# A change to a kernel

A Trainium2 kernel in Tile. Each change is traced through the code before it is run; then its result is given, and at the end why.

## The inputs

From the reference program:

~~~python
D_MODEL = 1024
BATCH = 1
SEQ = 256
DEPTH = 2
GRID_W = 64
CTX_LEN = 256
N_EVEN = (DEPTH + 1) // 2
N_ODD = DEPTH // 2
EPS = 1e-6
ADA_CHUNKS = 6
H_A = 8
Q_LORA = 256
KV_LORA = 128
NOPE_DIM = 64
ROPE_DIM = 32
QK_DIM = NOPE_DIM + ROPE_DIM
V_DIM = 64
ROPE_BASE = 10000.0
Q_BLOCK = 128
H_R = 8
DK_R = 64
DV_R = 64
RET_CHUNK = 128
RET_W = H_R * DK_R
MLA_IN = Q_LORA + KV_LORA + ROPE_DIM
IN_WIDTH = MLA_IN + 4 * RET_W
MIX_W = H_A * V_DIM + H_R * DV_R
S5_GROUP = 16
S5_GROUPS = D_MODEL // S5_GROUP
S5_STATE = 64
S5_CHUNK = 128
DT_MIN = 1e-3
DT_MAX = 1e-1
D_FF = 4 * D_MODEL
D_MIX = D_MODEL
POOL_WIDTH = D_MIX // 4
POOL_WINDOWS = (2, 4, 8, 16)
POOL_GROUP_DIM = POOL_WIDTH // len(POOL_WINDOWS)
NSA_WIDTH = D_MIX - POOL_WIDTH
N_Q_HEADS = 8
HEAD_DIM = NSA_WIDTH // N_Q_HEADS
N_KV_GROUPS = 2
HEADS_PER_GROUP = N_Q_HEADS // N_KV_GROUPS
KV_WIDTH = N_KV_GROUPS * HEAD_DIM
N_BRANCHES = 3
CMP_STRIDE = 16
CMP_BLOCK = 2 * CMP_STRIDE
SLC_BLOCK = 64
N_SELECT = 16
def setup_inputs(seed=0):
    out = dict(first_inputs(seed))
    for name, value in second_inputs(seed + 1).items():
        if name != "x":
            out[name + "_2"] = value
    return out
def setup_inputs(seed=0):
    import zlib
    import numpy as np
    out = dict(_drawn_inputs(seed))
    spreads = {}
    factors = {'norm1_g': 8.0,
     'norm2_g': 4.368,
     'mla_q_norm_g': 8.0,
     'mla_kv_norm_g': 8.0,
     'mla_qn_g': 8.0,
     'mla_kn_g': 8.0,
     's5_a_re_f': 64.0,
     's5_a_im_f': 40.112,
     's5_b_re_f': 53.896,
     's5_b_im_f': 58.088,
     's5_c_re_f': 54.288,
     's5_c_im_f': 56.384,
     's5_log_dt_f': 48.032,
     's5_a_re_b': 64.0,
     's5_a_im_b': 41.16,
     's5_b_re_b': 56.808,
     's5_b_im_b': 58.104,
     's5_c_re_b': 57.0,
     's5_c_im_b': 57.68,
     's5_log_dt_b': 48.416,
     'pool_scale_2': 22.99,
     'cmp_pos_k_2': 64.0,
     'cmp_pos_v_2': 41.588,
     'ln1_b_2': 3.453,
     'b_gate_2': 2.973,
     'cmp_k_w1_2': 3.662,
     'cmp_k_w2_2': 3.771}
    for name, (base, spread) in spreads.items():
        noise = np.random.default_rng([zlib.crc32(name.encode()), seed]).standard_normal(out[name].shape)
        drawn = base * np.exp(spread * noise) if base else spread * noise
        out[name] = jnp.asarray(drawn.astype(out[name].dtype))
    for name, factor in factors.items():
        out[name] = (out[name] * factor).astype(out[name].dtype)
    return out
~~~

## The kernel

This version passes the check below. Parts that the changes do not touch are left out, as marked.

~~~python
import math
from contextlib import ExitStack
import numpy as np
import concourse.bass as bass
import concourse.tile as tile
from concourse import mybir
F32 = mybir.dt.float32
F32R = mybir.dt.float32r
BF16 = mybir.dt.bfloat16
I32 = mybir.dt.int32
AF = mybir.ActivationFunctionType
OP = mybir.AluOpType
# ... lines 13 to 16 left out
S = 256
# ... lines 18 to 62 left out
class Vec:
    def __init__(self):
        self.cols, self.off, self.n = [], {}, 0
    def add(self, name, a):
# ... lines 67 to 72 left out
        self.cols.append(a)
# ... lines 74 to 76 left out
def _consts():
# ... lines 78 to 97 left out
    c.add("dd", d)
# ... lines 99 to 218 left out
    def add(n, a, b=None):
# ... lines 220 to 252 left out
class K:
    def __init__(s, tc, A, out, voff, coff, ctx, dbg=None):
        s.tc, s.nc, s.A, s.out, s.dbg = tc, tc.nc, A, out, dbg or {}
        s.voff, s.coff = voff, coff
        e = ctx.enter_context
        s.ctx = ctx
        s.const = e(tc.tile_pool(name="const", bufs=1))
        s.wraw = e(tc.tile_pool(name="wraw", bufs=4))
        s.whi = e(tc.tile_pool(name="whi", bufs=4))
        s.wlo = e(tc.tile_pool(name="wlo", bufs=4))
        s.sm = e(tc.tile_pool(name="sm", bufs=2))
        s.pp = e(tc.tile_pool(name="pp", bufs=8, space=PSUM))
        s.res = e(tc.tile_pool(name="res", bufs=1, side="right"))
# ... lines 266 to 271 left out
    def ps(s, shape=(128, 512)):
        return s.pp.tile(list(shape), F32, name="ps", tag="ps")
# ... lines 274 to 276 left out
    def mm(s, out, lhsT, rhs, start=True, stop=True):
        s.last = s.nc.tensor.matmul(out, lhsT, rhs, start=start, stop=stop)
        if s.hold:
            s.after(s.hold, s.last)
            s.hold = None
# ... lines 282 to 288 left out
    def v(s, name):
        o, n = s.voff[name]
        return s.vec[:, o:o + n]
# ... lines 292 to 296 left out
        raw = s.wraw.tile([128, UC], F32, name="raw", tag="raw")
# ... lines 298 to 300 left out
        for _ in range(n):
# ... lines 302 to 305 left out
        raw, w = s.raws.pop(i)
# ... lines 307 to 331 left out
    def fmul(s, ps, name, u, x, nk=KT, m=128):
        hi, lo = s.unit(name, u)
        for k in range(nk):
            o = slice(k * m, (k + 1) * m)
            s.mm3(ps, (hi[:, o], lo[:, o]), x[k], k == 0, k == nk - 1)
    def fmulg(s, outs, x, nk=KT, m=128, early=0):
# ... lines 338 to 340 left out
        for k in range(early):
            o = slice(k * m, (k + 1) * m)
            for (ps, _, _), (hi, lo) in zip(outs, w):
                s.mm3(ps, (hi[:, o], lo[:, o]), x[k], k == 0, k == nk - 1)
        for k in range(early, nk):
            o = slice(k * m, (k + 1) * m)
# ... lines 347 to 349 left out
        for (ps, _, _), (hi, _) in zip(outs, w):
            for k in range(early, nk):
                s.mm(ps, hi[:, k * m:(k + 1) * m], x[k][1], False, k == nk - 1)
    def raw_begin(s, units, g, cols, es=None):
        nc = s.nc
        s.exr = ExitStack()
        if es:
            s.exr.callback(es.close)
        xrp = s.exr.enter_context(s.tc.tile_pool(name="xr", bufs=1, side="right"))
        hi, lo = (xrp.tile([128, KT, S + 2], F32R, name="xr" + n) for n in "hl")
        for j, (c, f) in enumerate(cols):
            nc.scalar.activation(hi[:, :, S + j], c, AF.Copy, scale=f)
# ... lines 362 to 364 left out
        s.raw = []
        s.rawg = s.raw_mul(units)
    def raw_add(s, k, v):
        hi, lo, g = s.xr
        s.nc.scalar.activation(hi[:, k, 0:S], v, AF.Copy, scale=g[:, k:k + 1])
        s.nc.vector.scalar_tensor_tensor(lo[:, k, 0:S], in0=v, scalar=g[:, k:k + 1], in1=hi[:, k, 0:S],
                                         op0=OP.mult, op1=OP.subtract)
    def raw_mul(s, units):
        hi, lo, _ = s.xr
        for i in range(0, len(units), 2):
            w = [s.unit(*u) for u in units[i:i + 2]]
            ps = [s.ps([128, S + 2]) for _ in w]
            for k in range(KT):
                if i == 0 and k == KT - 1:
                    s.n_pool = POOL_UNITS
                for z, (a, b) in zip(ps, w):
                    o = slice(k * 128, (k + 1) * 128)
# ... lines 382 to 385 left out
        for _ in range(n if s.xr else 0):
# ... lines 387 to 395 left out
        V = nc.vector
# ... lines 397 to 403 left out
        V.scalar_tensor_tensor(qd(t), in0=n[0], scalar=c[:, 0:1], in1=qd(ps[:, 0:S]), op0=OP.mult, op1=OP.add)
        V.tensor_tensor(qd(t), qd(t), n[1], op=OP.mult)
# ... lines 406 to 417 left out
    def setup(s):
        nc = s.nc
        s.vec = s.const.tile(list(s.A["vec"].shape), F32, name="vec")
        o, _ = s.voff["lg"]
# ... lines 422 to 430 left out
        V = nc.vector
# ... lines 432 to 442 left out
        for hp in range(4):
            for a in range(2):
                nc.gpsimd.memset(s.selh[64 * a:64 * a + 64, hp, 2 * hp + a:24:8], 1.0)
# ... lines 446 to 454 left out
        for i in range(6):
            g, j = divmod(i, 3)
# ... lines 457 to 460 left out
    def ada_begin(s):
# ... lines 462 to 466 left out
        nc.scalar.activation(th, cT, AF.Tanh, scale=0.5)
# ... lines 468 to 476 left out
        ps = s.ps()
# ... lines 478 to 497 left out
    def ada_load(s, q):
        w = [s.r2(F32) for _ in range(KT)]
# ... lines 500 to 503 left out
        ps = s.ps([128, 128])
# ... lines 505 to 509 left out
    def ada_quarter(s, q, ps):
# ... lines 511 to 516 left out
        d = slice(2 * q, 2 * q + 2)
# ... lines 518 to 526 left out
    def colsum(s, out, sq, q, start, stop, rows=128, w=None):
# ... lines 528 to 537 left out
        ps = s.ps() if out is None else out
# ... lines 539 to 552 left out
        ps = s.ps()
# ... lines 554 to 562 left out
                sq = s.sq.tile([128, T2], F32, name="sq", tag="sq")
# ... lines 564 to 571 left out
    def modnorm_steps(s, mk, x, bc, halves, gs, sh, mt=None):
        nc = s.nc
        for k in range(KT):
            h, lw = mk(), mk()
            t = (mt or mk)(F32)
            for c0, c1, m in halves:
                nc.vector.scalar_tensor_tensor(t[:, c0:c1], in0=x[:, k, c0:c1], scalar=gs[:, k, m:m + 1],
                                               in1=bc[:, c0:c1], op0=OP.mult, op1=OP.mult)
                nc.scalar.activation(h[:, c0:c1], t[:, c0:c1], AF.Identity, bias=sh[:, k, m:m + 1])
            def low(k=k, h=h, lw=lw, t=t):
                for c0, c1, m in halves:
                    s.low = nc.vector.scalar_tensor_tensor(lw[:, c0:c1], in0=t[:, c0:c1], scalar=sh[:, k, m:m + 1],
                                                           in1=h[:, c0:c1], op0=OP.add, op1=OP.subtract)
# ... lines 585 to 587 left out
        for _, low in out:
            low()
        return [o for o, _ in out]
    def modnorm_raw(s, mk, x, st):
        nc = s.nc
        _, _, g = s.xr
# ... lines 594 to 598 left out
        out = [(mk(), mk()) for _ in range(KT)]
        def apply():
            for k, (h, w) in enumerate(out):
                t = s.sq.tile([128, S], F32, name="lt", tag="lt", bufs=4)
                nc.vector.scalar_tensor_tensor(t, in0=x[:, k, 0:S], scalar=g[:, k:k + 1], in1=bc[:, 0:S],
                                               op0=OP.mult, op1=OP.mult)
                nc.scalar.activation(h, t, AF.Identity, bias=sh[:, k:k + 1])
                nc.vector.scalar_tensor_tensor(w, in0=t, scalar=sh[:, k:k + 1], in1=h, op0=OP.add, op1=OP.subtract)
                yield
        s.lng = apply()
        return out
    def split(s, src, h, lw):
        s.nc.scalar.copy(h, src)
        s.nc.vector.tensor_tensor(lw, src, h, op=OP.subtract)
        return h, lw
    def layer0(s):
        nc, tc = s.nc, s.tc
        x = s.x0 = s.res.tile([128, KT, T2], F32, name="x0")
        for k in range(0, KT, 2):
            nc.sync.dma_start(x[:, k:k + 2], s.A["xT"][:, k:k + 2])
# ... lines 619 to 625 stand in the diff
            s.cst = {}
            s.l0_proj(es, mx, x, H2)
            ohl = s.l0_attn(mx)
            m = s.mod[0]
            st = s.ps([128, 128])
            s.wout0(ohl, range(4, KT))
            sa = s.r2(F32)
            for d in range(KT):
                if d < WO0:
                    ps = s.wo[d][1]
                else:
                    ps = s.ps()
                    s.fmul(ps, "wout", d, ohl)
                for c0, c1, mm_ in H2:
                    nc.vector.scalar_tensor_tensor(x[:, d, c0:c1], in0=ps[:, c0:c1],
                                                   scalar=m[:, 2, d, mm_:mm_ + 1], in1=x[:, d, c0:c1],
                                                   op0=OP.mult, op1=OP.add)
                sq = s.sq.tile([128, T2], F32, name="sq", tag="sq") if d else sa
                nc.scalar.activation(sq, x[:, d], AF.Square)
                s.colacc(st, sq, 128, d, (sa, sa))
            s.dump("xm0", x)
        with ExitStack() as es:
            s.mlp(0, x, T2, H2, s.fill0(es), st)
        s.dump("x0", x)
    def ret_decay(s, mx):
        nc = s.nc
        V = nc.vector
        lg, y, w, z = (s.sm.tile([128, 16], F32, name="lg" + n) for n in "abcd")
        nc.scalar.activation(y, s.v("lg"), AF.Exp, scale=math.log(2.0))
        s.after(s.q0, V.tensor_scalar(w, y, -1.0, 1.0, op0=OP.mult, op1=OP.add))
        V.tensor_scalar(lg, w, -1.0, 1.0, op0=OP.mult, op1=OP.add)
        V.tensor_scalar(z, lg, 0.0, None, op0=OP.is_equal)
        V.tensor_tensor(lg, lg, z, op=OP.add)
        V.reciprocal(lg, lg)
        nc.scalar.activation(w, w, AF.Ln)
        V.tensor_tensor(w, w, z, op=OP.subtract)
        V.tensor_tensor(lg, lg, w, op=OP.mult)
        s.lg = mx.tile([128, 3, 16], F32, name="lgv")
# ... lines 664 to 666 left out
    def l0_proj(s, es, mx, x, halves):
        nc, tc = s.nc, s.tc
        V = nc.vector
# ... lines 670 to 673 left out
        wq.append(s.ada_load(1))
# ... lines 675 to 678 left out
        bc = s.rms_bcast(x, T2, pre=lambda: qs.append(s.ada_product(wq[0])))
        bs = s.r2(F32)
# ... lines 681 to 683 left out
        norm = s.modnorm_steps(s.r2, x, bs, halves, gs, s.mod[0][:, 0])
# ... lines 685 to 687 left out
        def quarter(q):
            s.ada_quarter(q, qs.pop() if q == 0 else s.ada_product(wq[q]))
            d = slice(2 * q, 2 * q + 2)
            V.scalar_tensor_tensor(gs[:, d], in0=s.mod[0][:, 1, d], scalar=1.0,
                                   in1=gv[:, d].unsqueeze(2).to_broadcast([128, 2, 2]), op0=OP.add, op1=OP.mult)
            for _ in range(2):
                hl, low = next(norm)
                low()
                h.append(hl)
        quarter(0)
        s.q0 = s.low
        for q in range(4):
# ... lines 700 to 702 left out
            for k in range(2):
# ... lines 704 to 706 left out
                o = slice(k * 512, (k + 1) * 512)
# ... lines 708 to 712 left out
                o = slice(kk * 128, (kk + 1) * 128)
                for z, (a, b) in zip(pz, wz):
                    s.mm3(z, (a[:, o], b[:, o]), h[kk], kk == 0, kk == 7)
        for n in ("mc", "ms", "rc", "rs", "dd"):
            o, w = s.coff[n]
            s.cst[n] = mx.tile([128, w], F32, name="c_" + n)
            nc.sync.dma_start(s.cst[n], s.A["cst"][:, o:o + w])
        rc, rs = s.c("rc"), s.c("rs")
        zc = [s.r2(F32) for _ in range(3)]
        s.kr = s.r2(F32)
        R = slice(64, 96)
# ... lines 724 to 738 left out
            sq = s.sq.tile([128, T2], F32, name="sq", tag="sq")
            nc.scalar.activation(sq, zc[i], AF.Square)
            s.colsum(st[i // 2], sq, 128, i != 1, i >= 1)
        sq = s.sq.tile([128, T2], F32, name="sq", tag="sq")
        nc.scalar.activation(sq[R], s.kr[R], AF.Square)
        s.colsum(kst, sq[R], 128, True, False, w=s.sel8[R])
        vv = mx.tile([128, 2, 128], F32, name="cv", tag="cv", bufs=1)
        V.tensor_scalar(vv[:, 0], st[0], 1.0 / 256, EPS, op0=OP.mult, op1=OP.add)
        V.tensor_scalar(vv[:, 1], st[1], 1.0 / 128, EPS, op0=OP.mult, op1=OP.add)
        rr = s.rsqrt(vv, [128, 2, 128], "c", pool=mx)
        r3 = s.parts(mx, rr, [128, 2, 128])
        V.tensor_scalar(s.kr[R], s.kr[R], kg[R, 0:1], None, op0=OP.mult)
        t = s.sq.tile([128, S], F32, name="shf", tag="shf")
        V.stream_shuffle(t[R], s.kr[R, 0:S], SWAP)
        V.tensor_tensor(t[R], t[R], ms[R], op=OP.mult)
        V.tensor_tensor(s.kr[R, 0:S], s.kr[R, 0:S], mc[R], op=OP.mult)
        V.tensor_tensor(s.kr[R, 0:S], s.kr[R, 0:S], t[R], op=OP.add)
        s.rv = []
        for t in range(4):
            mu = s.sm.tile([128, 8], F32, name="rvm", tag="rvm")
            p3 = pv[t].rearrange("p (h e) -> p h e", h=8)
            V.tensor_reduce(mu, p3, axis=AX.X, op=OP.add)
            V.tensor_scalar(mu, mu, 1.0 / 64, None, op0=OP.mult)
            rv = s.r2(F32)
            V.tensor_tensor(rv.rearrange("p (h e) -> p h e", h=8), p3,
                            mu.unsqueeze(2).to_broadcast([128, 8, 64]), op=OP.subtract)
            s.rv.append(rv)
        s.ret_decay(mx)
        s.s5_prologue()
        slab = es.enter_context(tc.tile_pool(name="slabq", bufs=9))
        s.rq, s.rk, s.sg = [], [], []
        for i in range(4, 12):
            ps = s.ps()
            s.fmul(ps, "win", i, h)
            f = 1.0 if i % 2 == 0 else 0.125
            dst = s.r2(F32)
            (s.rq if i % 2 == 0 else s.rk).append(dst)
            nc.scalar.activation(dst, ps, AF.Copy, scale=f)
            sh = s.sq.tile([128, S], F32, name="shf", tag="shf")
            V.stream_shuffle(sh, dst[:, 0:S], SWAP)
            nc.gpsimd.tensor_tensor(sh, sh, rs, op=OP.mult)
            V.tensor_tensor(dst[:, 0:S], dst[:, 0:S], rc, op=OP.mult)
            V.tensor_tensor(dst[:, 0:S], dst[:, 0:S], sh, op=OP.add)
            if i == 5:
                bq = s.colbcast3(r3[:, 0])
                bk = s.colbcast3(r3[:, 1])
                zs = []
                for n in range(3):
                    g = s.v("qng")[:, n:n + 1] if n < 2 else s.v("kvng")
                    V.scalar_tensor_tensor(zc[n], in0=zc[n], scalar=g, in1=(bk if n == 2 else bq),
                                           op0=OP.mult, op1=OP.mult)
                    zs.append(s.split(zc[n], s.r2(), s.r2()))
        uq = [s.unit("wuq", k) for k in range(2)]
        s.ka = []
        qst = s.ps([128, 128])
        s.qa = [slab.tile([128, T2], F32, name="slabq", tag="slabq") for _ in range(8)]
        def turn(q):
            t = s.sq.tile([128, S], F32, name="shf", tag="shf")
# ... lines 797 to 800 left out
        for i in range(6):
            g, j = divmod(i, 3)
            ps = s.ps()
            o = slice(i * 128, (i + 1) * 128)
# ... lines 805 to 807 left out
            sq = s.sq.tile([128, T2], F32, name="sq", tag="sq")
            nc.scalar.activation(sq, ps, AF.Square)
            V.tensor_scalar(q[:96], ps[:96], qg[:96, 0:1], None, op0=OP.mult)
            nc.scalar.activation(q4[32 * j:32 * j + 32], ps[96:128], AF.Copy, scale=qg[96:128, 1 + j:2 + j])
# ... lines 812 to 816 left out
        for hp in range(4):
            ps = s.ps()
            o = slice(hp * 128, (hp + 1) * 128)
            s.mm3(ps, (kh[:, o], kl[:, o]), zs[2], True, True)
            sq = s.sq.tile([128, T2], F32, name="sq", tag="sq")
            nc.scalar.activation(sq, ps, AF.Square)
            for a in range(2):
                k_ = s.r2(F32)
                s.ka.append(k_)
                r = slice(64 * a, 64 * a + 64)
                V.tensor_scalar(k_[:64], ps[r], kg[r, a:a + 1], None, op0=OP.mult)
                nc.gpsimd.tensor_copy(k_[R], s.kr[R])
            s.colsum(kst, sq, 128, False, hp == 3, w=s.selh[:, hp])
        s.va = []
        for t in range(4):
# ... lines 832 to 836 left out
            va = s.r2(F32)
            nc.scalar.copy(va, ps)
            s.va.append(va)
        vv = mx.tile([128, 2, 128], F32, name="cv", tag="cv", bufs=1)
        V.tensor_scalar(vv[:, 0], kst, 1.0 / 96, EPS, op0=OP.mult, op1=OP.add)
        V.tensor_scalar(vv[:, 1], qst, 1.0 / 96, EPS, op0=OP.mult, op1=OP.add)
        rr = s.rsqrt(vv, [128, 2, 128], "c", pool=mx)
        def gates(ts):
            for t in ts:
                ps = s.ps()
                s.fmul(ps, "win", 12 + t, h)
                th = s.sq.tile([128, T2], F32, name="hn", tag="hn")
                nc.scalar.activation(th, ps, AF.Tanh, scale=0.5)
                sg = s.r2(F32) if t < 3 else slab.tile([128, T2], F32, name="slabq", tag="slabq")
                V.scalar_tensor_tensor(sg, in0=th, scalar=1.0, in1=ps, op0=OP.add, op1=OP.mult)
                s.sg.append(sg)
        gates(range(2))
        pt = s.ps([128, 4, 32])
        nc.tensor.transpose(pt.rearrange("p j h -> p (j h)"), rr[:, 1], s.ident)
        s.rqs = mx.tile([128, 4, 8], F32, name="rqs")
        V.tensor_scalar(s.rqs, pt[:, :, 0:8], 96.0 ** -0.5, None, op0=OP.mult)
        r3 = s.parts(mx, rr[:, 0], [128, 128])
        for t in (2, 3):
            for hd in range(4 * t - 8, 4 * t - 4):
                bc = s.colbcast3(r3, hd, 96)
                V.tensor_tensor(s.ka[hd][:96], s.ka[hd][:96], bc[:96], op=OP.mult)
            gates((t,))
    def wout0(s, ohl, ks):
        for k in ks:
            o = slice(k * 128, k * 128 + 128)
            for (hi, lo), ps in s.wo:
                s.mm3(ps, (hi[:, o], lo[:, o]), ohl[k], k == 0, k == KT - 1)
    def l0_attn(s, mx):
        nc, tc = s.nc, s.tc
# ... lines 871 to 905 stand in the diff
                for a in range(2):
                    h = 2 * hp + a
                    sw, n = sws.pop((h, jt))
                    s.mm(po[64 * a:64 * a + 64, :n], s.rv[jt][:, h * 64:(h + 1) * 64], sw[:, :n], q == 0, q == 3)
            sq = s.sq.tile([128, T2], F32, name="sq", tag="sq")
            nc.scalar.activation(sq, po, AF.Square)
            V.tensor_tensor(s.sg[hp], po, s.sg[hp], op=OP.mult)
            s.colsum(st, sq, 128, hp == 0, hp == 3, w=s.selh[:, hp])
        def mla_score(h, t):
            n, k0 = (T2, 0) if t < 2 else (S, S)
            ps = s.ps()
            s.mm(ps[:, :n], s.qa[h][:96, t * 128:(t + 1) * 128], s.ka[h][:96, k0:k0 + n])
            m = s.sm.tile([128, 4], F32, name="mxv", bufs=6)
            V.tensor_reduce(m[:, 0:1], ps[:, :n], axis=AX.X, op=OP.max)
            rc_ = s.rqs[:, t, h:h + 1]
            V.tensor_scalar(m[:, 1:2], m[:, 0:1], rc_, -1.0, op0=OP.mult, op1=OP.mult)
            pe = s.r2(F32)
            nc.scalar.activation(pe[:, :n], ps[:, :n], AF.Exp, bias=m[:, 1:2], scale=rc_, accum_out=m[:, 2:3])
            V.reciprocal(m[:, 3:4], m[:, 2:3])
            V.tensor_scalar(pe[:, :n], pe[:, :n], m[:, 3:4], None, op0=OP.mult)
            sc[h, t] = pe, n
        def mla_tr(h, t):
            pe, n = sc.pop((h, t))
            nj = n // 128
            if t in (0, 2):
                pts[h, t // 2] = [s.r2(F32) for _ in range(nj // 2)]
            ptp = s.ps([128, 4, 128])
            for j in range(nj):
                nc.tensor.transpose(ptp[:, j], pe[:, j * 128:(j + 1) * 128], s.ident)
            i0 = (t % 2) * 128
            for i, p in enumerate(pts[h, t // 2]):
                cp = V.tensor_copy if i else nc.scalar.copy
                cp(p.rearrange("p (j i) -> p j i", j=2)[:, :, i0:i0 + 128], ptp[:, 2 * i:2 * i + 2])
        def mla_pv(hp):
            po = s.ps()
            for g, js in ((0, range(4)), (1, (2, 3))):
                for q, j in enumerate(js):
                    for a in range(2):
                        h = 2 * hp + a
                        p = pts[h, g][q // 2][:, (q % 2) * S:(q % 2) * S + S]
                        s.mm(po[64 * a:64 * a + 64, g * S:(g + 1) * S], s.va[j][:, h * 64:(h + 1) * 64], p,
                             q == 0, q == len(js) - 1)
            ohl[hp] = s.split(po, s.r2(), s.r2())
        items = [(h, t) for h in range(8) for t in range(4)]
# ... lines 950 to 963 stand in the diff
            j = i - LAG - 2
            if 0 <= j < len(items) and j % 8 == 7:
                ret_pv(j // 8)
                mla_pv(j // 8)
            if i % 2:
                next(ada, None)
        for _ in ada:
            pass
        vv = s.sm.tile([128, 128], F32, name="nv", tag="nv", bufs=1)
        V.tensor_scalar(vv, st, 1.0 / 64, EPS, op0=OP.mult, op1=OP.add)
        rr = s.parts(mx, s.rsqrt(vv, [128, 128], "n128"), [128, 128])
        s.wo = [(s.unit("wout", d), s.ps()) for d in range(WO0)]
        s.wout0(ohl, range(4))
        for hp in range(4):
            bc = s.ps()
            for j in range(4):
                for a in range(2):
                    h = 2 * hp + a
                    s.mm(bc[64 * a:64 * a + 64, j * 128:(j + 1) * 128],
                         s.oh3[:, j, h:h + 1].to_broadcast([128, 64]), rr)
            V.scalar_tensor_tensor(s.sg[hp], in0=s.sg[hp], scalar=0.5, in1=bc, op0=OP.mult, op1=OP.mult)
            ohl[4 + hp] = s.split(s.sg[hp], s.r2(), s.r2())
        return ohl
    def mlp(s, l, x, T, halves, fill=iter(()), st=None):
        nc, tc = s.nc, s.tc
        m = s.mod[l]
        with ExitStack() as es:
            s.sq = es.enter_context(tc.tile_pool(name="sqm", bufs=2))
            s.xrp = es.enter_context(tc.tile_pool(name="xrm", bufs=1)) if l else None
            hb = es.enter_context(tc.tile_pool(name="hid", bufs=5 if l == 0 else 32))
            eh = ExitStack()
            hp = eh.enter_context(tc.tile_pool(name="hm", bufs=16))
            mk = lambda: hp.tile([128, T], F32R, name="hm", tag="hm")
# ... lines 997 to 1004 left out
            for c in range(32 // nf):
                hid = []
                for f in range(nf):
# ... lines 1008 to 1016 left out
                    elif l == 0 and c == 0 and f < 2:
                        if f == 0:
                            first = [s.ps() for _ in range(2)]
                            s.fmulg([(z[:, :T], f"m1_{l}", i) for i, z in enumerate(first)], h)
# ... lines 1021 to 1024 left out
                    r = s.sq.tile([128, T], F32, name="sq", tag="sq")
                    nc.scalar.activation(r[:, :T], ps[:, :T], AF.Relu, bias=cb)
                    q = s.sq.tile([128, T], F32, name="hn", tag="hn")
# ... lines 1028 to 1030 left out
                    hid.append(s.split(q[:, :T], a, b))
                if c == 32 // nf - 1:
# ... lines 1033 to 1035 left out
                    if l:
                        s.xp = s.ctx.enter_context(tc.tile_pool(name="xp", bufs=1, side="right"))
                        s.xs = []
                    else:
# ... lines 1040 to 1042 left out
                        s.s5cp = s.s5g.enter_context(tc.tile_pool(name="s5cp", bufs=8, side="right"))
                        s.s5cs = {}
                if l == 0:
                    if c == 7:
                        s.oq = es.enter_context(tc.tile_pool(name="oq", bufs=1))
                    prep = s.s5_prep(x, c == 7)
                    for d in range(0, KT, 2):
# ... lines 1050 to 1060 left out
                        for i, f in at:
                            o = (i * 4 + f) * 128
                            s.mm3(ps[i][:, :T], (hi[:, o:o + 128], lo[:, o:o + 128]), hid[f], f == 0, f == nf - 1)
                            if f == nf - 1:
                                for c0, c1, mi in halves:
                                    nc.vector.scalar_tensor_tensor(x[:, d + i, c0:c1], in0=ps[i][:, c0:c1],
                                                                   scalar=m[:, 5, d + i, mi:mi + 1],
                                                                   in1=x[:, d + i, c0:c1], op0=OP.mult, op1=OP.add)
# ... lines 1069 to 1071 left out
                for d in range(KT if l else 0):
# ... lines 1073 to 1078 left out
                    for c0, c1, mi in halves:
                        nc.vector.scalar_tensor_tensor(x[:, d, c0:c1], in0=ps[:, c0:c1], scalar=m[:, 5, d, mi:mi + 1],
                                                       in1=x[:, d, c0:c1], op0=OP.mult, op1=OP.add)
                    nc.gpsimd.tensor_scalar(x[:, d, S:T2], x[:, d, 0:S], ALPHA, None, op0=OP.mult)
                    s.xs.append(s.split(x[:, d, 0:S], *(s.xp.tile([128, S], F32R, name=f"x{n}{d}", tag=f"x{n}{d}")
# ... lines 1084 to 1087 left out
    def fill0(s, es):
        yield from s.s5_tables(es)
    def s5_prologue(s):
        nc, tc = s.nc, s.tc
        V = nc.vector
# ... lines 1093 to 1098 left out
        with tc.tile_pool(name="s5p", bufs=1) as tp:
# ... lines 1100 to 1111 left out
            nc.scalar.activation(dt, s.v("sdt"), AF.Exp)
            s.after(s.q0, V.tensor_tensor(zr, dt, are, op=OP.mult))
            tt(zi, dt, aim, OP.mult)
            nc.scalar.activation(th, zr, AF.Tanh, scale=0.5)
            nc.scalar.activation(b, zr, AF.Exp)
# ... lines 1117 to 1126 left out
            nc.scalar.activation(hs, zi, AF.Sin, scale=0.5)
# ... lines 1128 to 1194 left out
            f, w = slice(0, 64), slice(64, 128)
# ... lines 1196 to 1203 left out
    def s5_tables(s, es):
# ... lines 1205 to 1210 left out
        tp = e2.enter_context(tc.tile_pool(name="s5t", bufs=1, side="right"))
        tp2 = e2.enter_context(tc.tile_pool(name="s5u", bufs=1, side="right"))
        V = nc.vector
# ... lines 1214 to 1227 left out
        def rotations(u):
            us = slice(8 * u, 8 * u + 8)
# ... lines 1230 to 1232 left out
            for k in range(6):
                n = 1 << k
                t1 = tp2.tile([128, 2, 8, n], F32, name="t1", tag="t1")
                t2 = tp2.tile([128, 2, 8, n], F32, name="t2", tag="t2")
                sh = [128, 2, 8, n]
                tt(t1, R[:, :, :, 0:n], un[:, k, 0, us].unsqueeze(1).unsqueeze(3).to_broadcast(sh), OP.mult)
                tt(t2, R[:, ::-1, :, 0:n], un[:, k, 1:3, us].unsqueeze(3).to_broadcast(sh), OP.mult)
                tt(R[:, :, :, n:2 * n], t1, t2, OP.add)
            nc.sync.dma_start(s.s5r[u].rearrange("p c g n -> p (c g n)"), R.rearrange("p c g n -> p (c g n)"))
        def elementwise(u, f):
            if f == 0:
# ... lines 1244 to 1247 left out
                bb = tp2.tile([128, 2, 8, 32], F32, name="bb", bufs=2)
                G.memset(bb, 0.0)
                cw = tp2.tile([128, 2, 8, 9, 16], F32, name="cw", bufs=2)
                live[u] = [bt, ct, bb, cw, {}]
            bt, ct, bb, cw, ws = live[u]
            gs = slice(4 * f, 4 * f + 4)
            us = slice(8 * u + 4 * f, 8 * u + 4 * f + 4)
# ... lines 1255 to 1257 left out
            br, bi = bb[:, 0, gs, 0:16], bb[:, 1, gs, 0:16]
# ... lines 1259 to 1278 left out
            t1 = tp2.tile(S4, F32, name="t1", tag="t1")
            t2 = tp2.tile(S4, F32, name="t2", tag="t2")
            wr = tp2.tile(S4, F32, name="wr", bufs=2)
            wi = tp2.tile(S4, F32, name="wi", bufs=2)
            tt(t1, pb(0), bb_(br), OP.mult)
            tt(t2, pb(1), bb_(bi), OP.mult)
            tt(wr, t1, t2, OP.subtract)
            tt(t1, pb(0), bb_(bi), OP.mult)
            tt(t2, pb(1), bb_(br), OP.mult)
            tt(wi, t1, t2, OP.add)
            ws[f] = wr, wi
        def matrices(u, f):
            bt, ct, bb, cw, ws = live[u]
            wt = tp2.tile([128, 2, 4, 128], F32, name="wt")
            for c, x in enumerate(ws.pop(f)):
# ... lines 1294 to 1300 left out
            for d in range(2):
                r = slice(64 * d, 64 * d + 64)
                for c in range(2):
                    for q in range(4):
                        g = 4 * f + q
                        s.mm(ps[d][32 * q:32 * q + 32], bb[r, c, g],
# ... lines 1307 to 1316 left out
            if f:
                for d in range(2):
                    r = slice(64 * d, 64 * d + 64)
# ... lines 1320 to 1335 left out
        s.s5op = s.s5o.enter_context(tc.tile_pool(name="s5o", bufs=4, side="right"))
        s.s5e = ExitStack()
        s.s5kp = s.s5e.enter_context(tc.tile_pool(name="s5k", bufs=2, side="right"))
        s.s5f = ExitStack()
        s.s5wp = s.s5f.enter_context(tc.tile_pool(name="s5wp", bufs=4, side="right"))
# ... lines 1341 to 1351 left out
    def s5_prep(s, x, on):
# ... lines 1353 to 1358 left out
        ps = s.ps([128, 8, KT, 2])
# ... lines 1360 to 1374 left out
        def turn(d):
            if d % 2 == 0:
                s.s5ot.append(s.s5op.tile([128, 8, 16, 8], F32, name="s5ot"))
            r = slice(64 * (d % 2), 64 * (d % 2) + 64)
# ... lines 1379 to 1381 left out
            for j, cpy in enumerate((nc.scalar.copy, nc.vector.tensor_copy)):
                cpy(s.s5ot[d // 2][r, :, :, j::2].rearrange("c g h a -> c (g h) a"),
                    pt[64 * j:64 * j + 64].rearrange("c a x -> c x a"))
        for d in range(KT):
            sq = s.sq.tile([128, T2], F32, name="sq", tag="sq") if d else acc
            for h in (slice(0, S), slice(S, T2)) if d == KT - 1 else (slice(0, T2),):
# ... lines 1388 to 1390 left out
            for c0, c1, mi in ((0, S, 0), (S, T2, 1)):
                nc.vector.tensor_scalar(o[:, :, c0 // 8:c1 // 8], pj(x[:, d, c0:c1]), gs[:, d, mi:mi + 1], None, op0=OP.mult)
# ... lines 1393 to 1409 left out
    def s5_load_r(s, i):
        R = s.s5wp.tile([128, 2, 8, 64], F32, name="s5R", bufs=3)
        s.nc.sync.dma_start(R.rearrange("p c g n -> p (c g n)"), s.s5r[i].rearrange("p c g n -> p (c g n)"))
        s.s5rs.append(R)
# ... lines 1414 to 1430 left out
    def layer1(s):
        nc, tc = s.nc, s.tc
        V = nc.vector
# ... lines 1434 to 1436 left out
        es = ExitStack()
        up = es.enter_context(tc.tile_pool(name="s5up", bufs=4))
        yp = es.enter_context(tc.tile_pool(name="s5yp", bufs=1))
# ... lines 1440 to 1443 left out
        zp = es.enter_context(tc.tile_pool(name="s5z", bufs=2))
        vv = s.sm.tile([128, 128], F32, name="nv", tag="nv", bufs=1)[:, 0:8]
        V.tensor_scalar(vv, s.s5st[:, 0], 1.0 / D, EPS, op0=OP.mult, op1=OP.add)
        V.scalar_tensor_tensor(vv, in0=s.s5st[:, 1], scalar=1.0 / D, in1=vv, op0=OP.mult, op1=OP.add)
        rt = s.rsqrt(vv, [128, 8], "n8")
        def norm(p):
            for j in range(8):
                z = ot[p][:, :, :, j]
                if p == 0 and j % 2:
                    V.tensor_scalar(z, z, rt[:, j:j + 1], None, op0=OP.mult)
                else:
                    nc.scalar.activation(z, z, AF.Copy, scale=rt[:, j:j + 1])
        def prep(p):
            norm(p)
            uk = up.tile([128, 8, 2, 64], F32, name="s5u")
            for gh in range(2):
                pu = s.ps([128, 4, 128])
                gq = slice(4 * gh, 4 * gh + 4)
# ... lines 1462 to 1469 left out
        for b in range(2):
            M = yp.tile([128, 8, 64], F32, name=f"s5M{b}")
            G.memset(M[:, :, 0:1], 0.0)
            mt.append(M)
        X = {}
        def post(i, Y, R, gs, E):
            n = gs.stop - gs.start
            q = slice(31, 63)
# ... lines 1478 to 1481 left out
            for c, op in enumerate((OP.subtract, OP.add)):
                E.tensor_tensor(p1[:, c], p1[:, c], p2[:, c], op=op)
            f, b = slice(0, 64), slice(64, 128)
            nc.scalar.copy(X[i][f, :, gs], p1[f])
            nc.scalar.copy(X[i][b, :, gs], p1[b, :, :, ::-1])
        def scan(i):
            R = s.s5rs.pop(0)
            Z = zp.tile([128, 2, 8, 64], F32, name="s5Z")
# ... lines 1490 to 1500 left out
            for f in range(2):
# ... lines 1502 to 1509 left out
                gs = slice(4 * f, 4 * f + 4)
                t1 = Z[:, :, gs]
                t2 = zp.tile([128, 2, 4, 64], F32, name="s5t2", bufs=T2B)
                V.tensor_tensor(t1, ps, R[:, 0, gs].unsqueeze(1).to_broadcast([128, 2, 4, 64]), op=OP.mult)
                V.tensor_tensor(t2, ps[:, ::-1], R[:, 1, gs].unsqueeze(1).to_broadcast([128, 2, 4, 64]), op=OP.mult)
                for c, op in enumerate((OP.add, OP.subtract)):
                    E = G if (f, c) in Z_POOL and i < 7 else V
                    E.tensor_tensor(Z[:, c, gs], t1[:, c], t2[:, c], op=op)
# ... lines 1518 to 1520 left out
            if i < 7:
                turn(Z, slice(0, 8))
                post(i, Z, R, slice(0, 8), G)
# ... lines 1524 to 1528 left out
        def output(i0, f):
# ... lines 1530 to 1540 left out
            cs = slice(64 * f, 64 * f + 64)
# ... lines 1542 to 1568 left out
        hp = es2.enter_context(tc.tile_pool(name="s5h", bufs=1, side="right"))
        hl = [(hp.tile([128, S], F32R, name=f"s5h{k}"), hp.tile([128, S], F32R, name=f"s5l{k}")) for k in range(KT)]
        for hf in range(2):
            for jb in range(2):
# ... lines 1573 to 1576 left out
                for q in range(4):
                    h, lw = hl[4 * hf + q]
                    cs = slice(128 * jb, 128 * jb + 128)
                    s.split(pt[:, :, q], h[:, cs].rearrange("p (j c) -> p j c", j=4),
                            lw[:, cs].rearrange("p (j c) -> p j c", j=4))
        gh = hp.tile([128, KT], F32, name="s5gh")
        V.tensor_scalar(gh, m[:, 2, :, 0], 0.5, None, op0=OP.mult)
        st = s.ps([128, 64])
        sa = hp.tile([128, S], F32, name="s5sa")
        for d in range(KT):
# ... lines 1587 to 1592 left out
            th = hp.tile([128, S], F32, name="s5th", bufs=2)
            nc.scalar.activation(th, pz[1], AF.Tanh, scale=0.5)
# ... lines 1595 to 1598 left out
            sq = hp.tile([128, S], F32, name="s5sq", bufs=2) if d else sa
# ... lines 1600 to 1605 left out
        es.close()
        s.dump("xm1", x[:, :, 0:S])
        s.mlp(1, x, S, [(0, S, 0)], st=st)
        s.dump("x1", x[:, :, 0:S])
    def layernorm(s, pool, r, st, l, i):
        nc = s.nc
        V = nc.vector
# ... lines 1613 to 1621 left out
        V.tensor_tensor(m2, mu, mu, op=OP.mult)
        V.tensor_tensor(vv, vv, m2, op=OP.subtract)
# ... lines 1624 to 1635 left out
        def apply():
            for k in range(KT):
# ... lines 1638 to 1641 left out
                nc.scalar.activation(h, t, AF.Identity, bias=b[:, k:k + 1])
# ... lines 1643 to 1661 left out
        sq = s.racc[1] if d == 0 else s.sq.tile([128, S], F32, name="rsq", tag="sq")
# ... lines 1663 to 1669 left out
    def ffn(s, l, f, x, ax):
        nc, tc = s.nc, s.tc
        r = s.rs
        with ExitStack() as es:
            hb = es.enter_context(tc.tile_pool(name=f"hid{l}{f}", bufs=1))
            hid = []
            raw = RAW if s.xr else 0
            for i in range(22):
                if 2 * i < raw:
                    pg, pu = (s.raw_get(n) for n in (2 * i, 2 * i + 1))
                    for z, c in (pg, pu):
                        nc.scalar.activation(z, z, AF.Identity, bias=c)
# ... lines 1682 to 1684 left out
                else:
                    pg, pu = s.ps([128, S]), s.ps([128, S])
                    s.fmulg([(z, f"f{f}gu_{l}", 2 * i + n) for n, z in enumerate((pg, pu))], x, early=KT)
# ... lines 1688 to 1690 left out
                nc.scalar.activation(th, pg, AF.Tanh, scale=0.5)
                nc.vector.scalar_tensor_tensor(th, in0=th, scalar=1.0, in1=pg, op0=OP.add, op1=OP.mult)
                nc.vector.scalar_tensor_tensor(th, in0=th, scalar=0.5, in1=pu, op0=OP.mult, op1=OP.mult)
                hid.append(s.split(th, hb.tile([128, S], F32R, name=f"hdh{i}"), hb.tile([128, S], F32R, name=f"hdl{i}")))
# ... lines 1695 to 1698 left out
            for d in range(KT):
                ps = s.ps([128, S])
                for j in range(22):
# ... lines 1702 to 1704 left out
                    o = slice(e % 8 * 128, e % 8 * 128 + 128)
# ... lines 1706 to 1708 left out
    def finish_begin(s, ax, i):
        nc = s.nc
        if i == 0:
            p = s.ctx.enter_context(s.tc.tile_pool(name="fin", bufs=1, side="right"))
# ... lines 1713 to 1717 left out
        n, a = divmod(i, 2)
# ... lines 1719 to 1722 left out
    def finish(s, hid):
        nc = s.nc
        V = nc.vector
        for n in range(2):
            ps = [s.ps() for _ in range(2)]
            cs = slice(512 * n, 512 * n + 512)
# ... lines 1729 to 1733 left out
            def sums(a):
                r = s.fin[a][:, cs]
                V.scalar_tensor_tensor(r, in0=ps[a], scalar=0.5, in1=r, op0=OP.mult, op1=OP.add)
                nc.scalar.activation(s.fsq, r, AF.Square, scale=math.sqrt(D), accum_out=s.fst[:, a, 2 + n:3 + n])
                V.tensor_reduce(s.fst[:, a, n:n + 1], r, axis=AX.X, op=OP.add)
            late = []
            for u in range(11):
                w = s.unit("f2d_1", 11 * n + u)
                products(0, u, w)
                if n and u >= 11 - FIN_LATE:
                    late.append((u, w))
# ... lines 1745 to 1754 left out
    def finish_norm(s, a):
        nc = s.nc
        V = nc.vector
# ... lines 1758 to 1760 left out
        V.scalar_tensor_tensor(w, in0=u, scalar=u, in1=q, op0=OP.mult, op1=OP.subtract)
# ... lines 1762 to 1765 left out
        for c0, c1, e in FIN_CUT:
            z, g, b = r[:, c0:c1], s.fgb[:, 0, c0:c1], s.fgb[:, 1, c0:c1]
            if e:
                nc.scalar.activation(z, z, AF.Identity, bias=t[:, 7:8])
                nc.gpsimd.tensor_tensor(z, z, g, op=OP.mult)
                nc.scalar.activation(z, z, AF.Copy, scale=rs[:, 0:1])
# ... lines 1772 to 1775 left out
            nc.sync.dma_start(s.out[a, :, c0:c1], z)
    def hybrid(s, l, x, ax):
        nc, tc = s.nc, s.tc
        r = s.rs
        V = nc.vector
        with ExitStack() as es:
            n1 = es.enter_context(tc.tile_pool(name=f"n1{l}", bufs=1))
# ... lines 1783 to 1790 left out
            n4 = es.enter_context(tc.tile_pool(name=f"n4{l}", bufs=1))
            ec = ExitStack()
            n3 = ec.enter_context(tc.tile_pool(name=f"n3{l}", bufs=1))
# ... lines 1794 to 1797 left out
            def proj(i, ps=None):
# ... lines 1799 to 1801 left out
                g, j = divmod(i, 3)
                f = 1.0 if g < 2 else 96.0 ** -0.5
                raw = isinstance(ps, tuple)
                for h, rows, src in ((j, slice(0, 96), slice(0, 96)), (3, slice(32 * j, 32 * j + 32), slice(96, 128))):
# ... lines 1806 to 1811 left out
                    if raw:
                        nc.scalar.activation(dst[rows], ps[0][src], AF.Identity, bias=ps[1][src])
                    else:
                        nc.scalar.activation(dst[rows], ps[src], AF.Copy, scale=f)
# ... lines 1816 to 1827 left out
            n5 = es.enter_context(tc.tile_pool(name=f"n5{l}", bufs=1))
            n2 = es.enter_context(tc.tile_pool(name=f"n2{l}", bufs=3))
# ... lines 1830 to 1839 left out
            def cmp_soft(a):
# ... lines 1841 to 1846 left out
                mx = n2.tile([128, 2, 4], F32, name="cmx", bufs=1)
                V.tensor_tensor(e, sc, s.cneg.unsqueeze(2).to_broadcast(w), op=OP.add)
                V.tensor_reduce(mx, e, axis=AX.X, op=OP.max)
                V.tensor_tensor(e, e, mx.unsqueeze(3).to_broadcast(w), op=OP.subtract)
                nc.scalar.activation(e, e, AF.Exp)
                V.tensor_tensor(e, e, s.cm.unsqueeze(2).to_broadcast(w), op=OP.mult)
                V.tensor_reduce(mx, e, axis=AX.X, op=OP.add)
                V.tensor_scalar(mx, mx, 1e-30, None, op0=OP.max)
                V.reciprocal(mx, mx)
                V.tensor_tensor(mx, mx, g4[:, :, 4 * a:4 * a + 4, 0], op=OP.mult)
                V.tensor_tensor(pc[:, :, a, :, 0:15], e, mx.unsqueeze(3).to_broadcast(w), op=OP.mult)
# ... lines 1858 to 1863 left out
            def score(h, t):
# ... lines 1865 to 1873 left out
                for b in range(2):
                    nc.scalar.activation(e[:, b], ps[:, b], AF.Exp, bias=m[:, 1, b:b + 1], accum_out=m[:, 2, b:b + 1])
# ... lines 1876 to 1895 left out
            def pv(j):
                po = s.ps([128, S])
                for n in range(5):
                    for q in range(4):
                        h, part = divmod(4 * j + q, 3)
                        g, c0 = h // 4, 32 * part
                        p0, p1 = pts[h]
                        out = po[32 * q:32 * q + 32]
                        if n == 0:
                            o32 = 32 * (h % 4)
                            s.mm(out, vcm[o32:o32 + 15, g, c0:c0 + 32], pct[o32:o32 + 15, g], True, False)
                            continue
                        b, k = divmod(n - 1, 2)
                        v = va[:, k, b * 192 + g * 96 + c0:b * 192 + g * 96 + c0 + 32]
# ... lines 1910 to 1913 left out
                ohl.append(s.split(po, n5.tile([128, S], F32R, name=f"noh{j}"), n5.tile([128, S], F32R, name=f"nol{j}")))
# ... lines 1915 to 1917 left out
            def wout(k1):
                if not wo:
                    wo.extend((s.unit(f"no_{l}", d), s.ps([128, S])) for d in range(2))
                    wo.append(0)
                for k in range(wo[2], k1):
                    o = slice(k * 128, k * 128 + 128)
# ... lines 1924 to 1931 left out
            for u in range(4):
                wh, wl = s.unit(f"nt_{l}", u)
                for t in range(2):
                    for k in range(2):
                        kk_ = 2 * u + k
                        o = slice(k * 408, (k + 1) * 408)
# ... lines 1938 to 1949 left out
            nc.scalar.activation(gt, gt, AF.Tanh, scale=0.5)
            V.tensor_scalar(gt, gt, 0.5, 0.5, op0=OP.mult, op1=OP.add)
            s.n_pool = POOL_ATT
            for i in range(len(items) + LAG + 2):
# ... lines 1954 to 1963 left out
                for a, i0 in enumerate(CMP_AT):
# ... lines 1965 to 1982 left out
            for d in range(KT):
# ... lines 1984 to 1987 left out
                else:
                    ps = s.ps([128, S])
                    hi, lo = s.unit(f"no_{l}", d)
                    for k in range(8):
                        o = slice(k * 128, k * 128 + 128)
# ... lines 1993 to 1995 left out
    def compress_in(s, n3, cx, kcv):
        out = []
        for i in range(2):
# ... lines 1999 to 2006 left out
            out.append(b)
        return out
    def compress(s, n1, n3, cw, cx, blk):
        nc = s.nc
        V = nc.vector
# ... lines 2012 to 2015 left out
        for i in range(2):
# ... lines 2017 to 2020 left out
            y4.append(n3.tile([128, 96], F32, name=f"cq{i}"))
# ... lines 2022 to 2024 left out
        for i in range(2):
# ... lines 2026 to 2033 left out
            nc.scalar.activation(z, z, AF.Tanh, scale=math.sqrt(2.0 / math.pi))
            V.scalar_tensor_tensor(y, in0=z, scalar=1.0, in1=y, op0=OP.add, op1=OP.mult)
            ys.append(y)
# ... lines 2037 to 2042 left out
        nc.scalar.activation(kcm[:, :, 0:15], p2[:96, :, 0:15], AF.Copy, scale=0.5)
# ... lines 2044 to 2047 left out
        nc.scalar.activation(vcm, p2, AF.Copy, scale=0.5)
        yield kcm, vcm
    def pool_sums(s, pool, l):
        nc = s.nc
        V = nc.vector
        PAD = 16
        out = []
        for n in range(2):
# ... lines 2056 to 2061 left out
            nc.scalar.activation(u[:, PAD:], ps, AF.Identity, bias=cb)
            def add(o, i, sh, rows=slice(0, 128)):
                V.tensor_tensor(o[rows, PAD:], i[rows, PAD:], i[rows, PAD - sh:PAD + S - sh], op=OP.add)
            hr = slice(64, 128)
# ... lines 2066 to 2073 left out
            out.append(b[:, PAD:])
        return out
    def pool_mix(s, n5, l, sums, pw):
        psc = s.v("psc").rearrange("p (l k) -> p l k", l=2)[:, l]
        ohl = []
        for n in range(2):
# ... lines 2080 to 2083 left out
            ohl.append(s.split(o, n5.tile([128, S], F32R, name=f"plh{n}"), n5.tile([128, S], F32R, name=f"pll{n}")))
        return ohl
    def block2(s):
        nc, tc = s.nc, s.tc
        x0 = s.x0
        e = s.ctx.enter_context
        s.xrp = e(tc.tile_pool(name="xrn", bufs=1))
        s.sq = e(tc.tile_pool(name="sq2", bufs=3))
        cp = e(tc.tile_pool(name="c2", bufs=1))
# ... lines 2093 to 2132 left out
~~~

## The check

Each version is built for the chip and then run in the instruction-level simulator with its race detector on. The run must end, and the outputs must be finite and agree with the reference within bounds. A version can fail by a data race, a semaphore race, a deadlock, NaN or inf, wrong values, a read of memory that it has not written, or a refusal by the build. The simulator fills memory that was never written with NaN and refuses most reads of bytes that still belong to an earlier tile. Tile gives a tile its slot at its first write; tiles of one tag take their slots in the order in which the code first writes them, while other ready work may be reordered; a deadlock over slots is found when the kernel is built.

## Change 1, to the kernel above

~~~diff
--- before.py
+++ after.py
@@ -619,7 +619,7 @@
         s.ada_begin()
         H2 = [(0, S, 0), (S, T2, 1)]
         with ExitStack() as es:
-            slab = es.enter_context(tc.tile_pool(name="slab", bufs=43))
+            slab = es.enter_context(tc.tile_pool(name="slab", bufs=35))
             mx = es.enter_context(tc.tile_pool(name="mx", bufs=1))
             s.sq = es.enter_context(tc.tile_pool(name="sq0", bufs=2))
             s.r2 = lambda dt=F32R: slab.tile([128, T2], dt, name="slab", tag="slab")
@@ -871,35 +871,34 @@
         V = nc.vector
         ohl = [None] * 8
         dd = s.c("dd")
-        dj = lambda jt: dd[:, 128 * (1 - jt):128 * (1 - jt) + S]
         st = s.ps([128, 128])
         sc, pts, tbs, sws = {}, {}, {}, {}
         def ret_table(h):
             lf, lb = s.lg[:, 0, h:h + 1], s.lg[:, 0, 8 + h:9 + h]
             nb = s.lg[:, 1, 8 + h:9 + h]
             bf, bb = s.lg[:, 2, h:h + 1], s.lg[:, 2, 8 + h:9 + h]
-            tbs[h] = []
-            for jt in range(2):
-                tb = s.r2(F32)
-                t1 = s.sq.tile([128, S], F32, name="rt1", tag="shf")
-                t2 = s.sq.tile([128, S], F32, name="rt2", tag="rt2")
-                V.tensor_scalar(t1, dj(jt), lf, None, op0=OP.mult)
-                V.scalar_tensor_tensor(t1, in0=dj(jt), scalar=nb, in1=t1, op0=OP.mult, op1=OP.min)
-                nc.scalar.activation(tb[:, S:], t1, AF.Exp)
-                nc.scalar.activation(tb[:, 0:S], dj(jt), AF.Exp, scale=lf, bias=bf)
-                nc.scalar.activation(t2, dj(jt), AF.Exp, scale=nb, bias=bb)
-                nc.gpsimd.tensor_tensor(tb[:, 0:S], tb[:, 0:S], t2, op=OP.add)
-                tbs[h].append(tb)
-        def ret_score(h, jt):
-            hp, a = divmod(h, 2)
-            r = slice(64 * a, 64 * a + 64)
+            tb = tbs[h] = mx.tile([128, 2, 384], F32, name="rtab", bufs=4)
+            t1, t2 = (s.sq.tile([128, 384], F32, name="rt" + n, tag="rt" + n) for n in "12")
+            V.tensor_scalar(t1, dd, lf, None, op0=OP.mult)
+            V.scalar_tensor_tensor(t1, in0=dd, scalar=nb, in1=t1, op0=OP.mult, op1=OP.min)
+            nc.scalar.activation(tb[:, 1], t1, AF.Exp)
+            nc.scalar.activation(tb[:, 0], dd, AF.Exp, scale=lf, bias=bf)
+            nc.scalar.activation(t2, dd, AF.Exp, scale=nb, bias=bb)
+            nc.gpsimd.tensor_tensor(tb[:, 0], tb[:, 0], t2, op=OP.add)
+        def ret_score(hp, jt):
             n = T2 if jt >= 2 else S
-            ps = s.ps()
-            s.mm(ps[:, :n], s.rk[hp][r, jt * 128:(jt + 1) * 128], s.rq[hp][r, :n])
-            sw = s.r2(F32)
-            tab = tbs[h][jt - 2] if jt >= 2 else tbs[h][jt][:, S:]
-            V.tensor_tensor(sw[:, :n], ps[:, :n], tab, op=OP.mult)
-            sws[h, jt] = sw, n
+            c0 = 128 * (1 - jt % 2)
+            pss = [s.ps() for _ in range(2)]
+            for a, ps in enumerate(pss):
+                r = slice(64 * a, 64 * a + 64)
+                s.mm(ps[:, :n], s.rk[hp][r, jt * 128:(jt + 1) * 128], s.rq[hp][r, :n])
+            for a, ps in enumerate(pss):
+                h = 2 * hp + a
+                sw = s.r2(F32)
+                tab = tbs[h][:, 2 - n // S:, c0:c0 + S]
+                v = lambda z: z[:, :n].rearrange("p (b i) -> p b i", i=S)
+                V.tensor_tensor(v(sw), v(ps), tab, op=OP.mult)
+                sws[h, jt] = sw, n
         def ret_pv(hp):
             po = s.ps()
             for q, jt in enumerate((2, 3, 0, 1)):
@@ -950,14 +949,15 @@
         LAG = 3
         ada = s.ada_steps(0, (1, 2))
         ret_table(0)
+        ret_table(1)
         for i in range(len(items) + LAG + 3):
             if i < len(items):
                 h, t = items[i]
                 mla_score(h, t)
-                jt = (2, 3, 0, 1)[t]
-                ret_score(h, jt)
-                if t == 1 and h < 7:
-                    ret_table(h + 1)
+                if i % 2 == 0:
+                    ret_score(h // 2, (2, 3, 0, 1)[i % 8 // 2])
+                if i % 4 == 1 and i < 24:
+                    ret_table(i // 4 + 2)
             j = i - LAG
             if 0 <= j < len(items):
                 mla_tr(*items[j])
~~~

### Trace

1. The hunks in order.
 - `slab` pool: `bufs=43` becomes 35. The tag `slab` behind `s.r2` has tiles `[128, T2]`.
 - `dj` is removed. `ret_table` now writes one tile `rtab` `[128, 2, 384]` in `mx`, bufs 4, with scratch `rt1`/`rt2` `[128, 384]` in `sq0`. The slab tables go.
 - `ret_score(hp, jt)` handles two heads. It uses two `ps` tiles and two `sw` slab tiles, with `tab = tbs[h][:, 2 - n // S:, c0:c0 + S]`.
 - Driver: `ret_table(1)` is added up front, scores run on even `i`, and tables are built when `i % 4 == 1 and i < 24`.

2. Table contents. The old `dj(0)` is `dd[:, 128:384]` and `dj(1)` is `dd[:, 0:256]`, so 384 columns cover both. Old columns `S:` held the exponential of the minimum, now `tb[:, 1]`. Old columns `0:S` held the sum, now `tb[:, 0]`. For jt=2, n=512: the index starts at 0 and c0=128, giving `[128, 2, 256]`. For jt=3, c0=0. For jt=0, n=256: index 1:, c0=128. For jt=1, c0=0. Each matches its old slice, and `v(z)` gives b=2 or b=1 to match. Values close.

3. Legality. `nc.gpsimd.tensor_tensor(tb[:, 0], tb[:, 0], t2, ...)` touches SBUF only. The `V.tensor_tensor` has one PSUM input, `v(ps)`, and writes SBUF. The two score matmuls contract over partitions 0-63 and 64-127, which are different row tiles. The Trainium skill's PSUM page forbids two row tiles in one bank at once; `pss = [s.ps() for _ in range(2)]` makes two live tiles, each a full 2 KiB bank. That closes.

4. Are tables and scores in time? `ret_table` calls: 0 and 1 up front, then i=1 gives 2, i=5 gives 3, i=9 gives 4, and so on to i=21 giving 7. `ret_score(h // 2, ...)` at i=0,2,4,6 uses heads 0,1; at i=8 it uses heads 2,3, built at i=1 and 5; at i=24 heads 6,7, built at i=17 and 21. `rtab` 4 reuses slot 0 after head 0's last score at i=6, before i=9. `ret_pv(0)` comes at i=12, after the eight `sws` entries of pair 0 exist. `ret_pv(3)` comes at i=36, and the last score is at i=30. Keys and order close.

5. Space. Slab frees 8 × 2048 = 16384 bytes. `rtab` adds 4 × 3072 = 12288. `rt1` adds 2 × 1536 = 3072, and `rt2` grows from 2 × 1024 to 2 × 1536, adding 1024. `shf` stays for other uses. The sum is 16384 added against 16384 freed, so no space is gained or lost.

6. Can 35 slab slots carry `l0_proj`? This function is unchanged, so its demand is unchanged. Long-lived slab tiles:
 - `h`: `modnorm_steps(s.r2, ...)` makes `h, lw = mk(), mk()` for KT=8, so 16 tiles. They are read by `s.fmul(ps, "win", 12 + t, h)` up to t=3.
 - `s.rv`: 4, read in `ret_pv`.
 - `s.rq` and `s.rk`: i=4..11, 8 tiles, read in `ret_score`.
 - `s.ka`: 8. `s.va`: 4. `s.sg` for t<3: 3. The fourth gate and `qa` use `slabq`.
 In code order the sum at `sg[2]` is 16+4+8+8+4+3 = 43, exactly the old `bufs`. The new table home relieves only `l0_attn`, not this point.

7. Could reordering lower the demand? Ready work may move, so the sum in code order is not yet proof. The question is whether the last `h` readers can run before some slab writes. Tiles of tag `ps` are also first written in code order, with 8 slots. Consider the first write of `ka[7]`, `V.tensor_scalar(k_[:64], ps[r], ...)` at hp=3. For all of `h` to be free, gate t=3 must already have written its `ps`. Slab order puts `va` (4) and `sg[0..2]` after `ka[7]`, so their source banks would all still be held: 4 + 3. The hp=3 bank feeding `ka[7]` is held too, making 8. `colbcast3` for heads 6 and 7 also yields banks consumed only into `ka[6]` and `ka[7]`. No bank is left for gate t=3. So `h` is live on every schedule when `ka[7]` is first written.

8. What else is live there? `s.kr` is, because `nc.gpsimd.tensor_copy(k_[R], s.kr[R])` for `ka[7]` is still to come. `rv`, `rq` and `rk` have their last readers in `l0_attn`, whose `ps` tiles come later still in tag order. The eight `ka` tiles are read by `mla_score`, also in `l0_attn`. Count: 16 + 4 + 8 + 8 + 1 = 37, before the two `zs[2]` tiles. 37 exceeds 35. The slot for `ka[6]` or `ka[7]` waits for a release of `h`, that release waits for gate t=3, and gate t=3 waits for banks whose evacuation needs later slab slots. This is a cycle.

9. Do left-out lines alter this? The lines for `mm3` and the V loads are not printed, but both `hi` and `lo` of `x[k]` are passed to it, and the printed tiles alone reach 37. Hidden `s.r2` tiles could only add to it.

10. Attention phase, briefly. At i=12 seven `sw` pairs have been issued in code order, alongside `rv`, `va`, `sg`, the remaining `ka`, and `pts`. Removing at most four slab table tiles does not offset eight lost slots there either, but step 8 is met first.

11. Weighing. The rewritten tables, indices, banks and byte total all hold. The cut to 35 slots leaves `l0_proj` with at least 37 tiles that cannot be released, on every schedule. The forecast is a slot deadlock, found while the kernel is built.

Verdict before the run: it deadlocks (chance of passing: 4 in 100).

### Result

The version deadlocked.

~~~text
DeadlockException: Deadlock detected!
Tile rtab_2098 (needed by I-2103, InstActivation from kernel.py::884) is waiting for a slot of tag 'rtab' (without tag= or offset=, a tile's tag is its name) of pool 'mx' (bufs=4); all of that tag's slots are held by rtab_1858, rtab_1867, rtab_1902, rtab_1996.
Tile rt1_2347 (needed by I-2349, InstTensorScalarPtr from kernel.py::882) is waiting for a slot of tag 'rt1' (without tag= or offset=, a tile's tag is its name) of pool 'sq0' (bufs=2); all of that tag's slots are held by rt1_2099, rt1_2234.
Tile rt2_2348 (needed by I-2353, InstActivation from kernel.py::886) is waiting for a slot of tag 'rt2' (without tag= or offset=, a tile's tag is its name) of pool 'sq0' (bufs=2); all of that tag's slots are held by rt2_2100, rt2_2235.
Tile slab_1620 (needed by I-1622, InstTensorCopy from kernel.py::828) is waiting for a slot of tag 'slab' (without tag= or offset=, a tile's tag is its name) of pool 'slab' (bufs=35); all of that tag's slots are held by slab_1111, slab_1149, slab_1212, slab_1250, slab_1288, slab_1326, slab_1364, slab_1402, slab_1572, slab_1575, slab_1588, slab_1591, slab_1604, slab_1607, slab_334, slab_335, slab_343, slab_344, slab_439, slab_440, slab_448, slab_449, slab_538, slab_539, slab_547, slab_548, slab_637, slab_638, slab_646, slab_647, slab_728, slab_850, slab_855, slab_860, slab_865.
Tile raw_1772 (needed by I-1773, InstDMACopy from kernel.py::298) is waiting for a slot of tag 'raw' (without tag= or offset=, a tile's tag is its name) of pool 'wraw' (bufs=4); all of that tag's slots are held by raw_1415, raw_1560, raw_1667, raw_1702.
Tile ps_1802 (needed by I-1803, InstMatmult from kernel.py::278) is waiting for a slot of tag 'ps' (without tag= or offset=, a tile's tag is its name) of pool 'pp' (bufs=8); all of that tag's slots are held by ps_1614, ps_1630, ps_1636, ps_1642, ps_1648, ps_1666, ps_1701, ps_1771.
[cut]
~~~

## Trying a fix

Steps 6 to 8 found this fault. The 35 listed `slab` holders match sixteen of `h`, eight of `rq`/`rk`, four of `rv`, six of `ka` and likely `s.kr`; slab_1620 is `ka[6]`. The repair must restore 43 slots within the old space. Step 10's attention pressure needs curing too.

~~~diff
--- before.py
+++ after.py
@@ -620,5 +620,5 @@
         H2 = [(0, S, 0), (S, T2, 1)]
         with ExitStack() as es:
-            slab = es.enter_context(tc.tile_pool(name="slab", bufs=35))
+            slab = es.enter_context(tc.tile_pool(name="slab", bufs=43))
             mx = es.enter_context(tc.tile_pool(name="mx", bufs=1))
             s.sq = es.enter_context(tc.tile_pool(name="sq0", bufs=2))
@@ -878,12 +878,13 @@
             nb = s.lg[:, 1, 8 + h:9 + h]
             bf, bb = s.lg[:, 2, h:h + 1], s.lg[:, 2, 8 + h:9 + h]
-            tb = tbs[h] = mx.tile([128, 2, 384], F32, name="rtab", bufs=4)
-            t1, t2 = (s.sq.tile([128, 384], F32, name="rt" + n, tag="rt" + n) for n in "12")
+            t0, t1 = (s.r2(F32)[:, 0:384] for _ in range(2))
+            tbs[h] = [t0, t1]
+            t2 = s.sq.tile([128, T2], F32, name="hn", tag="hn")[:, 0:384]
             V.tensor_scalar(t1, dd, lf, None, op0=OP.mult)
             V.scalar_tensor_tensor(t1, in0=dd, scalar=nb, in1=t1, op0=OP.mult, op1=OP.min)
-            nc.scalar.activation(tb[:, 1], t1, AF.Exp)
-            nc.scalar.activation(tb[:, 0], dd, AF.Exp, scale=lf, bias=bf)
+            nc.scalar.activation(t1, t1, AF.Exp)
+            nc.scalar.activation(t0, dd, AF.Exp, scale=lf, bias=bf)
             nc.scalar.activation(t2, dd, AF.Exp, scale=nb, bias=bb)
-            nc.gpsimd.tensor_tensor(tb[:, 0], tb[:, 0], t2, op=OP.add)
+            nc.gpsimd.tensor_tensor(t0, t0, t2, op=OP.add)
         def ret_score(hp, jt):
             n = T2 if jt >= 2 else S
@@ -896,7 +897,7 @@
                 h = 2 * hp + a
                 sw = s.r2(F32)
-                tab = tbs[h][:, 2 - n // S:, c0:c0 + S]
-                v = lambda z: z[:, :n].rearrange("p (b i) -> p b i", i=S)
-                V.tensor_tensor(v(sw), v(ps), tab, op=OP.mult)
+                for b, tab in enumerate(tbs[h][2 - n // S:]):
+                    bs = slice(b * S, (b + 1) * S)
+                    V.tensor_tensor(sw[:, bs], ps[:, bs], tab[:, c0:c0 + S], op=OP.mult)
                 sws[h, jt] = sw, n
         def ret_pv(hp):
@@ -955,8 +956,8 @@
                 h, t = items[i]
                 mla_score(h, t)
-                if i % 2 == 0:
-                    ret_score(h // 2, (2, 3, 0, 1)[i % 8 // 2])
-                if i % 4 == 1 and i < 24:
-                    ret_table(i // 4 + 2)
+            if 4 <= i < len(items) + 4 and i % 2 == 0:
+                ret_score((i - 4) // 8, (2, 3, 0, 1)[(i - 4) % 8 // 2])
+            if 8 < i < 28 and i % 8 in (1, 3):
+                ret_table(2 * (i // 8) + i % 8 // 2)
             j = i - LAG
             if 0 <= j < len(items):
~~~

The projection gets its 43 slots back. Tables lie in slab slots and scratch in the existing `hn` tag, so the printed pools need less space than before the change. Scores start four iterations later, so only eight `sw` tiles await `ret_pv`; with bank lookahead the count before it stays near 41. Tables 2 and 3 precede i=12, and pair 3 ends at i=34, before i=36. Hidden slab or `hn` use in `ada_steps` is the main risk. Chance of passing: 77 in 100.

The patched version passed the check.

The run confirms that 43 slots with these hunks pass; the patched version was not run on a chip. The patch cures the fault but gives up the smaller pool, the single table tile and the single multiply for n=512. "Must restore 43 slots" is unproven: the printed floor is 37. "Only eight `sw` tiles" is false: at i=12 two more precede `ret_pv(0)`. No run tested the later scores alone.

## Why change 1 failed

The deciding rule comes from the stated check: tiles of one tag are first written in code order, so for `slab` and `ps` alike a later tile cannot overtake a waiting one. With 35 slots, `ka[6]` waits for a release of `h`, whose last reader is gate t=3. That gate waits for a bank, while the eight held banks drain only into `ka[6]` and later `slab` tiles. Before the change, `bufs=43` equalled the code-order sum of the printed tiles of `l0_proj`, so the banks could drain into `slab` and the last readers of `h` could run.

On a chip. The build stops while the instructions are being ordered, so no program exists and nothing reaches a chip.

On a chip. The build stops while the instructions are being ordered, so no program exists and nothing reaches a chip.

The trace in hindsight. Steps 6 to 8 decided it.

Step 8 is false in "before the two `zs[2]` tiles": the 35 holders leave no room for a `zs` tile, so the figure to add is 0, not 2. Its "`ka[6]` or `ka[7]`" is settled as `ka[6]`. Step 9's doubt is settled too: the holders are fully explained by printed tiles.

Step 10's pressure in the attention phase at 35 slots was not run. The patched version shows only that 43 slots, with tables back in `slab` and scores four iterations later, get through that phase.

To carry over. When a change cuts the `bufs` of a shared tag, count the tiles that are live in every phase using that tag, not only the rewritten one. Include the PSUM banks that must drain into later slots before the oldest holders can be released.
